# Second MLP matmul: ordering and placement of the SP queue's reloads of activation tiles into the rotating operand slots

A Trainium2 kernel in raw Bass, reviewed for correctness before it was run.

## The reference

~~~python
import math
import jax, jax.numpy as jnp
from jax import lax
import numpy as np
D_MODEL = 1024
BATCH = 1
SEQ = 1024
DEPTH = 2
HEAD_DIM = 64
Q_HEADS = 8
KV_HEADS = 2
GROUP = Q_HEADS // KV_HEADS
ATTN_WIDTH = Q_HEADS * HEAD_DIM
KV_WIDTH = KV_HEADS * HEAD_DIM
WINDOW = 128
BLOCK = 128
POOL_WIDTH = D_MODEL - ATTN_WIDTH
POOL_WINDOWS = (2, 4, 8, 16)
POOL_GROUPS = len(POOL_WINDOWS)
POOL_GC = POOL_WIDTH // POOL_GROUPS
EVEN_IN = ATTN_WIDTH + 2 * KV_WIDTH + ATTN_WIDTH + POOL_WIDTH + POOL_WIDTH
EVEN_MIX = ATTN_WIDTH + POOL_WIDTH
CONV_WIDTH = D_MODEL
CONV_K = 31
ODD_IN = 3 * CONV_WIDTH
EPS = 1e-6
NEG = -1e30
N_EVEN = (DEPTH + 1) // 2
N_ODD = DEPTH // 2
def rms_norm(x, g):
    xf = x.astype(jnp.float32)
    y = xf * lax.rsqrt(jnp.mean(xf * xf, axis=-1, keepdims=True) + EPS)
    return (y * g.astype(jnp.float32)).astype(x.dtype)
def alibi_slopes(n):
    return jnp.exp2(-8.0 * jnp.arange(1, n + 1, dtype=jnp.float32) / n)
def sliding_window_attention(q, k, v, sinks):
    B, S, _ = q.shape
    nb = S // BLOCK
    q = q.reshape(B, nb, BLOCK, KV_HEADS, GROUP, HEAD_DIM)
    k = k.reshape(B, nb, BLOCK, KV_HEADS, HEAD_DIM)
    v = v.reshape(B, nb, BLOCK, KV_HEADS, HEAD_DIM)
    kpad = jnp.zeros_like(k[:, :1])
    vpad = jnp.zeros_like(v[:, :1])
    kk = jnp.concatenate([jnp.concatenate([kpad, k[:, :-1]], axis=1), k], axis=2)
    vv = jnp.concatenate([jnp.concatenate([vpad, v[:, :-1]], axis=1), v], axis=2)
    scores = jnp.einsum('bnqkgd,bnskd->bnkgqs', q, kk).astype(jnp.float32) * (HEAD_DIM ** -0.5)
    qi = jnp.arange(BLOCK)[:, None] + BLOCK
    sj = jnp.arange(2 * BLOCK)[None, :]
    dist = qi - sj
    key_pos = jnp.arange(nb)[:, None, None] * BLOCK + sj[None] - BLOCK
    valid = (dist >= 0)[None] & (dist < WINDOW)[None] & (key_pos >= 0)
    slopes = alibi_slopes(Q_HEADS).reshape(KV_HEADS, GROUP)
    bias = -slopes[:, :, None, None] * dist.astype(jnp.float32)
    scores = jnp.where(valid[None, :, None, None], scores + bias, NEG)
    sink = sinks.astype(jnp.float32).reshape(KV_HEADS, GROUP)[None, None, :, :, None, None]
    mx = jnp.maximum(jnp.max(scores, axis=-1, keepdims=True), sink)
    p = jnp.exp(scores - mx)
    p = p / (jnp.sum(p, axis=-1, keepdims=True) + jnp.exp(sink - mx))
    out = jnp.einsum('bnkgqs,bnskd->bnqkgd', p.astype(vv.dtype), vv)
    return out.reshape(B, S, ATTN_WIDTH)
def multiscale_pool(u, pool_w, pool_scale):
    B, S, _ = u.shape
    uf = u.astype(jnp.float32).reshape(B, S, POOL_GROUPS, POOL_GC)
    cs = jnp.concatenate([jnp.zeros_like(uf[:, :1]), jnp.cumsum(uf, axis=1)], axis=1)
    t = jnp.arange(S)[:, None]
    win = jnp.array(POOL_WINDOWS, dtype=jnp.int32)[None, :]
    lo = jnp.maximum(t + 1 - win, 0)
    cnt = (t + 1 - lo).astype(jnp.float32)
    lower = cs[:, lo, jnp.arange(POOL_GROUPS)[None, :]]
    pooled = (cs[:, 1:] - lower) / cnt[None, :, :, None] - uf
    y = jnp.einsum('bsgc,gcd->bsgd', pooled, pool_w.astype(jnp.float32))
    y = y * pool_scale.astype(jnp.float32).reshape(POOL_GROUPS, POOL_GC)
    return y.reshape(B, S, POOL_WIDTH).astype(u.dtype)
def even_mixer(h, w_in, sinks, pool_w, pool_scale, w_out):
    proj = h @ w_in
    splits = np.cumsum([ATTN_WIDTH, KV_WIDTH, KV_WIDTH, ATTN_WIDTH, POOL_WIDTH]).tolist()
    q, k, v, ga, u, gb = jnp.split(proj, splits, axis=-1)
    ya = sliding_window_attention(q, k, v, sinks).astype(h.dtype) * jax.nn.silu(ga)
    yb = multiscale_pool(u, pool_w, pool_scale) * jax.nn.silu(gb)
    return jnp.concatenate([ya, yb], axis=-1) @ w_out
def odd_mixer(h, w_in, dw_w, dw_b, ln_g, ln_b, w_out):
    proj = h @ w_in
    a, b, gate = jnp.split(proj, [CONV_WIDTH, 2 * CONV_WIDTH], axis=-1)
    glu = a * jax.nn.sigmoid(b)
    conv = lax.conv_general_dilated(
        glu, dw_w.astype(glu.dtype), window_strides=(1,), padding=[(CONV_K - 1, 0)],
        dimension_numbers=('NWC', 'WIO', 'NWC'), feature_group_count=CONV_WIDTH)
    cf = conv.astype(jnp.float32) + dw_b.astype(jnp.float32)
    mu = jnp.mean(cf, axis=-1, keepdims=True)
    var = jnp.mean(jnp.square(cf - mu), axis=-1, keepdims=True)
    cn = (cf - mu) * lax.rsqrt(var + EPS) * ln_g.astype(jnp.float32) + ln_b.astype(jnp.float32)
    y = jax.nn.silu(cn).astype(h.dtype) * jax.nn.silu(gate)
    return y @ w_out
def first_inputs(seed: int = 0) -> dict:
    key = jax.random.key(seed)
    ks = jax.random.split(key, 16)
    f32 = jnp.float32
    nrm = lambda k, shape, s: jax.random.normal(k, shape, f32) * s
    return {
        'x': nrm(ks[0], (BATCH, SEQ, D_MODEL), 1.0),
        'pre_norm': 1.0 + nrm(ks[1], (DEPTH, D_MODEL), 0.05),
        'post_norm': 1.0 + nrm(ks[2], (DEPTH, D_MODEL), 0.05),
        'a_w_in': nrm(ks[3], (N_EVEN, D_MODEL, EVEN_IN), D_MODEL ** -0.5),
        'a_sinks': nrm(ks[4], (N_EVEN, Q_HEADS), 0.5),
        'b_pool_w': nrm(ks[5], (N_EVEN, POOL_GROUPS, POOL_GC, POOL_GC), POOL_GC ** -0.5),
        'b_pool_scale': 1.0 + nrm(ks[6], (N_EVEN, POOL_WIDTH), 0.1),
        'ab_w_out': nrm(ks[7], (N_EVEN, EVEN_MIX, D_MODEL), EVEN_MIX ** -0.5),
        'c_w_in': nrm(ks[8], (N_ODD, D_MODEL, ODD_IN), D_MODEL ** -0.5),
        'c_dw_w': nrm(ks[9], (N_ODD, CONV_K, 1, CONV_WIDTH), CONV_K ** -0.5),
        'c_dw_b': nrm(ks[10], (N_ODD, CONV_WIDTH), 0.02),
        'c_ln_g': 1.0 + nrm(ks[11], (N_ODD, CONV_WIDTH), 0.05),
        'c_ln_b': nrm(ks[12], (N_ODD, CONV_WIDTH), 0.02),
        'c_w_out': nrm(ks[13], (N_ODD, CONV_WIDTH, D_MODEL), CONV_WIDTH ** -0.5),
    }
def first_block(x, pre_norm, post_norm, a_w_in, a_sinks, b_pool_w, b_pool_scale, ab_w_out,
              c_w_in, c_dw_w, c_dw_b, c_ln_g, c_ln_b, c_w_out):
    for layer in range(DEPTH):
        h = rms_norm(x, pre_norm[layer])
        if layer % 2 == 0:
            i = layer // 2
            y = even_mixer(h, a_w_in[i], a_sinks[i], b_pool_w[i], b_pool_scale[i], ab_w_out[i])
        else:
            i = layer // 2
            y = odd_mixer(h, c_w_in[i], c_dw_w[i], c_dw_b[i], c_ln_g[i], c_ln_b[i], c_w_out[i])
        x = x + rms_norm(y, post_norm[layer])
    return x
DEPTH_2 = 1
N_META = 16
D_MIX = D_MODEL
D_ATTN = D_MIX // 2
N_ATTN_HEADS = D_ATTN // HEAD_DIM
D_CONV = D_MIX - D_ATTN
N_CONV_GROUPS = D_CONV // HEAD_DIM
CONV_WIDTH_2 = 3
D_FF = 4 * D_MODEL
Q_BLOCK = 128
EPS_2 = 1e-5
NEG_INF = -1e30
D_IN_PROJ = 3 * D_ATTN + N_ATTN_HEADS + 3 * D_CONV
def rms_norm_2(x, g):
    xf = x.astype(jnp.float32)
    y = xf * lax.rsqrt(jnp.mean(xf * xf, axis=-1, keepdims=True) + EPS_2)
    return (y * g.astype(jnp.float32)).astype(x.dtype)
def head_rms_norm(y, n_groups, g):
    b, l, c = y.shape
    yf = y.astype(jnp.float32).reshape(b, l, n_groups, c // n_groups)
    yf = yf * lax.rsqrt(jnp.mean(yf * yf, axis=-1, keepdims=True) + EPS_2)
    return (yf.reshape(b, l, c) * g.astype(jnp.float32)).astype(y.dtype)
def forgetting_attention(q, k, v, log_f):
    L = q.shape[1]
    cum = jnp.cumsum(log_f.astype(jnp.float32), axis=1).transpose(0, 2, 1)
    scale = HEAD_DIM ** -0.5
    n_blocks = (L - N_META) // Q_BLOCK
    bounds = [(0, N_META)] + [(N_META + i * Q_BLOCK, N_META + (i + 1) * Q_BLOCK)
                              for i in range(n_blocks)]
    outs = []
    for lo, hi in bounds:
        qb, kb, vb = q[:, lo:hi], k[:, :hi], v[:, :hi]
        s = jnp.einsum('bqhd,bkhd->bhqk', qb, kb,
                       preferred_element_type=jnp.float32) * scale
        decay = cum[:, :, lo:hi, None] - cum[:, :, None, :hi]
        causal = jnp.arange(hi)[None, :] <= jnp.arange(lo, hi)[:, None]
        s = jnp.where(causal, s + decay, NEG_INF)
        p = jax.nn.softmax(s, axis=-1)
        outs.append(jnp.einsum('bhqk,bkhd->bqhd', p.astype(vb.dtype), vb))
    return jnp.concatenate(outs, axis=1)
def causal_depthwise_conv(u, w):
    L = u.shape[1]
    up = jnp.pad(u, ((0, 0), (CONV_WIDTH_2 - 1, 0), (0, 0)))
    y = w[0] * up[:, 0:L]
    for kk in range(1, CONV_WIDTH_2):
        y = y + w[kk] * up[:, kk:kk + L]
    return y
def second_inputs(seed: int = 0) -> dict:
    key = jax.random.key(seed)
    ks = jax.random.split(key, 14)
    f32 = jnp.float32
    x = jax.random.normal(ks[0], (BATCH, SEQ, D_MODEL), f32)
    meta_tokens = jax.random.normal(ks[1], (N_META, D_MODEL), f32)
    norm_mix_g = 1.0 + 0.02 * jax.random.normal(ks[2], (DEPTH_2, D_MODEL), f32)
    w_in = jax.random.normal(ks[3], (DEPTH_2, D_MODEL, D_IN_PROJ), f32) * D_MODEL ** -0.5
    b_f = (jnp.linspace(1.0, 6.0, N_ATTN_HEADS, dtype=f32)[None, :]
           + 0.1 * jax.random.normal(ks[4], (DEPTH_2, N_ATTN_HEADS), f32))
    conv_w = jax.random.normal(ks[5], (DEPTH_2, CONV_WIDTH_2, D_CONV), f32) * CONV_WIDTH_2 ** -0.5
    out_norm_g = 1.0 + 0.02 * jax.random.normal(ks[6], (DEPTH_2, D_MIX), f32)
    w_out = jax.random.normal(ks[7], (DEPTH_2, D_MIX, D_MODEL), f32) * D_MIX ** -0.5
    norm_mlp_g = 1.0 + 0.02 * jax.random.normal(ks[8], (DEPTH_2, D_MODEL), f32)
    w_ff1 = jax.random.normal(ks[9], (DEPTH_2, D_MODEL, D_FF), f32) * D_MODEL ** -0.5
    w_ff2 = jax.random.normal(ks[10], (DEPTH_2, D_FF, D_MODEL), f32) * D_FF ** -0.5
    final_norm_g = 1.0 + 0.02 * jax.random.normal(ks[11], (D_MODEL,), f32)
    return {"x": x, "meta_tokens": meta_tokens, "norm_mix_g": norm_mix_g, "w_in": w_in,
            "b_f": b_f, "conv_w": conv_w, "out_norm_g": out_norm_g, "w_out": w_out,
            "norm_mlp_g": norm_mlp_g, "w_ff1": w_ff1, "w_ff2": w_ff2,
            "final_norm_g": final_norm_g}
def second_block(x, meta_tokens, norm_mix_g, w_in, b_f, conv_w, out_norm_g, w_out,
              norm_mlp_g, w_ff1, w_ff2, final_norm_g):
    B = x.shape[0]
    meta = jnp.broadcast_to(meta_tokens.astype(x.dtype)[None], (B, N_META, D_MODEL))
    h = jnp.concatenate([meta, x], axis=1)
    L = h.shape[1]
    split_at = [D_ATTN, 2 * D_ATTN, 3 * D_ATTN, 3 * D_ATTN + N_ATTN_HEADS,
                3 * D_ATTN + N_ATTN_HEADS + D_CONV, 3 * D_ATTN + N_ATTN_HEADS + 2 * D_CONV]
    for layer in range(DEPTH_2):
        xn = rms_norm_2(h, norm_mix_g[layer])
        proj = jnp.einsum('bld,de->ble', xn, w_in[layer])
        q, k, v, f_logit, b_gate, c_gate, u = jnp.split(proj, split_at, axis=-1)
        log_f = jax.nn.log_sigmoid(f_logit.astype(jnp.float32) + b_f[layer].astype(jnp.float32))
        hs = (B, L, N_ATTN_HEADS, HEAD_DIM)
        y_attn = forgetting_attention(q.reshape(hs), k.reshape(hs), v.reshape(hs), log_f)
        y_attn = y_attn.reshape(B, L, D_ATTN)
        y_conv = b_gate * causal_depthwise_conv(c_gate * u, conv_w[layer].astype(u.dtype))
        y = jnp.concatenate([head_rms_norm(y_attn, N_ATTN_HEADS, out_norm_g[layer, :D_ATTN]),
                             head_rms_norm(y_conv, N_CONV_GROUPS, out_norm_g[layer, D_ATTN:])],
                            axis=-1)
        h = h + jnp.einsum('ble,ed->bld', y, w_out[layer])
        hn = rms_norm_2(h, norm_mlp_g[layer])
        a = jnp.square(jax.nn.relu(jnp.einsum('bld,df->blf', hn, w_ff1[layer])))
        h = h + jnp.einsum('blf,fd->bld', a, w_ff2[layer])
    h = rms_norm_2(h, final_norm_g)
    return h[:, N_META:]
def setup_inputs(seed=0):
    out = dict(first_inputs(seed))
    for name, value in second_inputs(seed + 1).items():
        if name != "x":
            out[name + "_2"] = value
    return out
def reference(
    x, pre_norm, post_norm, a_w_in, a_sinks, b_pool_w, b_pool_scale, ab_w_out, c_w_in, c_dw_w,
    c_dw_b, c_ln_g, c_ln_b, c_w_out, meta_tokens_2, norm_mix_g_2, w_in_2, b_f_2, conv_w_2,
    out_norm_g_2, w_out_2, norm_mlp_g_2, w_ff1_2, w_ff2_2, final_norm_g_2,
):
    x = first_block(
        x, pre_norm, post_norm, a_w_in, a_sinks, b_pool_w, b_pool_scale, ab_w_out, c_w_in,
        c_dw_w, c_dw_b, c_ln_g, c_ln_b, c_w_out,
    )
    return second_block(
        x, meta_tokens_2, norm_mix_g_2, w_in_2, b_f_2, conv_w_2, out_norm_g_2, w_out_2,
        norm_mlp_g_2, w_ff1_2, w_ff2_2, final_norm_g_2,
    )
_drawn_inputs = setup_inputs
def setup_inputs(seed=0):
    import zlib
    import numpy as np
    out = dict(_drawn_inputs(seed))
    spreads = {}
    factors = {'a_sinks': 3.003,
     'c_ln_b': 3.596,
     'norm_mix_g_2': 3.249,
     'out_norm_g_2': 40.784,
     'norm_mlp_g_2': 12.432,
     'final_norm_g_2': 19.163}
    for name, (base, spread) in spreads.items():
        noise = np.random.default_rng([zlib.crc32(name.encode()), seed]).standard_normal(out[name].shape)
        drawn = base * np.exp(spread * noise) if base else spread * noise
        out[name] = __import__('jax').numpy.asarray(drawn.astype(out[name].dtype))
    for name, factor in factors.items():
        out[name] = (out[name] * factor).astype(out[name].dtype)
    return out
~~~

## The kernel before

This version failed with a semaphore race:

~~~text
SemaphoreRace: SP (I-851) increments semaphore 102:x_in2 from 32 to 48 and is not ordered after Activation (I-15928)'s wait for it >= 32, which can be met by SP (I-837) (incremented it to 32) and also by this update: on hardware the wait may pass after either.
~~~

Parts that the change does not touch are left out, as marked.

~~~python
from contextlib import ExitStack
import concourse.bass as bass
from concourse import mybir
ALU = mybir.AluOpType
ACT = mybir.ActivationFunctionType
AX = mybir.AxisListType
F32 = mybir.dt.float32
F32R = mybir.dt.float32r
BF16 = mybir.dt.bfloat16
I32 = mybir.dt.int32
P = 128
S = 1024
D = 1024
KD = D // P
NB = S // P
HALF = 512
HD = 64
HEADS = 8
GROUP = 4
META = 16
L = META + S
LP = 9 * P
MA = (META + HALF) // 2
DF = 4 * D
TAPS = 31
NEG = -1e30
WINDOWS = (2, 4, 8, 16)
EPS_A, EPS_B = 1e-6, 1e-5
QK_SCALE = HD ** -0.5
# ... lines 30 to 35 left out
C_MLP = C_OUT2 + KD
FG = 4
NG = DF // (FG * P)
C_END = C_MLP + 2 * NG * FG
Q0, K0, V0, U0, GB0, GA0 = 0, 4, 5, 6, 10, 14
OUT0, IN1, OUT1, IN2 = "out0", "in1", "out1", "in2"
N_A, N_B, N_G = "a", "b", "gate"
CONV_GROUPS = ((0, 1, 2, 3, 6, 7), (0, 1, 2, 3, 6, 7))
TAP_GROUPS = ((4, 0), (4, 1))
ADD_GROUP = 5
GLU_ORDER = (4, 5, 0, 1, 2, 3, 6, 7)
TAP_BATCH = (0, 6, 11, 16, 21, 26, TAPS)
ORDER0 = [*range(GB0), *range(GA0, GA0 + 4), *range(GB0, GA0)]
WORDER = [C_IN0 + n for n in ORDER0]
# ... lines 50 to 55 left out
P_GATEA = len(WORDER)
WORDER += [C_IN1 + 3 * g + 2 for g in range(KD)]
P_IN1C = len(WORDER)
LAST_GLU = [(g, n) for g in GLU_ORDER[5:] for n in (1, 0)]
# ... lines 60 to 63 left out
P_GATEB = len(WORDER)
# ... lines 65 to 69 left out
P_KA = len(WORDER)
# ... lines 71 to 73 left out
P_REST = len(WORDER)
REST = [*range(C_IN2 + 8, C_IN2 + 17), *range(C_IN2 + 21, C_IN2 + 25)]
# ... lines 76 to 78 left out
P_MLP = len(WORDER)
# ... lines 80 to 82 left out
NP = NG * FG // 2
WORDER += [FF1[0], FF1[2]]
P_END = len(WORDER)
EARLY = ((0, 1), (1, 1), (0, 2), (1, 2))
PRODUCTS = list(EARLY) + [(n, q) for n in range(2) for q in (5, 6, 7, 4, 3)]
PRODUCTS += [(n, q) for n in range(2, NP) for q in (1, 5, 6, 7, 2, 4, 3)]
MADE = {product: i + 1 for i, product in enumerate(PRODUCTS)}
U2, U3, C22, R22, C11, R11, C21, R21, C12, R12 = range(10)
TAKEN = [(0, t) for t in (U2, U3, C22, R22, C11, R11, C21, R21)] + [(1, C11), (1, R11), (0, C12), (0, R12)]
TAKEN += [(1, t) for t in (U2, U3, C22, R22, C21, R21, C12, R12)]
TAKEN += [(n, t) for n in range(2, NP) for t in (U2, U3, C22, R22, R11, C21, R21, C12, R12)]
TOOK = {taken: i + 1 for i, taken in enumerate(TAKEN)}
SQUARED = [(0, R22), (0, R11), (0, R21), (1, R11), (0, R12)] + [(1, t) for t in (R22, R21, R12)]
SQUARED += [(n, t) for n in range(2, NP) for t in (R22, R11, R21, R12)]
QUARTER = {R11: 0, R12: 1, R21: 2, R22: 3}
SUMS = [(1, 0), (1, 1), (1, 2), (1, 3), (3, 0), (3, 1), (3, 2), (3, 3)] + [(4, k) for k in range(4)]
HIGHS = [(0, 0)] + [o for k in range(1, 5) for o in ((0, k), (1, k - 1))] + [(0, k) for k in range(5, KD)]
HIGHS += [(i, part) for i in (3, 2, 4) for part in range(2)]
LOWS = [(0, 0), (0, 1)] + [o for k in range(2, 6) for o in ((0, k), (1, k - 2))] + [(0, 6), (0, 7)]
LOWS += [(i, part) for i in (3, 2, 4) for part in range(2)]
W_LOWS = [(2, 0), (1, 2), (1, 3), (2, 1)] + [o for n in range(2, NP) for o in ((1, n), (2, n)) if o not in ((1, 2), (1, 3))]
W_LOWS += [(0, i) for i in range(4 * NG * FG)]
ORDER = (1, 5, 6, 7, 2, 4, 3)
PAIRED = ((1, 5), (6, 7), (2, 4), (3,))
NC = NG * FG
TILES = [(0, r) for r in range(7)]
TILES += [(c // FG + (c % FG > 0), r) for c in range(1, NC) for r in ((6,), (0, 1), (2, 3), (4, 5))[c % FG]
          if c // FG + (c % FG > 0) < NG]
COPIES = [(0, 2), (1, 2)] + [(n, 1) for n in range(NP)]
JOBS = [(OUT0, k, 0) for k in range(KD)] + [(OUT0, k, 1) for k in range(KD)]
# ... lines 113 to 122 left out
JOB = {job: n for n, job in enumerate(JOBS)}
ADDS = [P_IN1A + n for n in range(10, 16)] + [P_IN1B + n for n in range(10)] + [P_GATEA + n for n in range(8)]
# ... lines 125 to 130 left out
USE = {C_IN0 + n: USE0 + i for i, n in enumerate(ORDER0)}
USE.update({c: USE0 + 18 + n for n, c in enumerate(REST)})
USE.update({C_OUT2 + n: USE0 + 18 + len(REST) + n for n in range(KD)})
USE_MLP = USE0 + 18 + len(REST) + KD
X_IN0, X_OUT0, X_IN1, X_OUT1, X_IN2, X_MLP = 0, (8, 16), (24, 32), (40, 56), (48, 64), 72
G_PRE0, G_POST0, G_PRE1, G_POST1, G_DWB, G_LNG, G_LNB, G_MIX, G_OUTN, G_MLP = range(10)
NGAIN = 10
NW = 3
N_PRE0, N_MLP = range(2)
H_POST0, H_PRE1, H_LN, H_POST1, H_MIX = range(5)
LA = LB = 264
SQ_BANK = {(0, H_POST0): 6, (0, H_PRE1): 6, (0, H_LN): 6, (0, H_POST1): 5, (0, H_MIX): 5,
           (1, H_POST0): 5, (1, H_PRE1): 6, (1, H_LN): 7, (1, H_POST1): 7, (1, H_MIX): 7}
ADD_BANK = {(0, H_POST0): 7, (1, H_POST0): 7, (0, H_POST1): 6, (1, H_POST1): 4}
SCALED_BANKS = {(0, H_PRE1): (6, 7), (1, H_PRE1): (6, 7), (0, H_MIX): (5, 6), (1, H_MIX): (6, 7)}
GATED_BANKS = ((5, 6), (6, 7))
# ... lines 147 to 159 left out
def build(nc, x, meta, weights, gains, taps, pool_w, pool_scale, conv_w, b_f, sinks, final_g, out):
    with ExitStack() as ctx:
# ... lines 162 to 172 left out
        X = fixed("X", [P, KD, S])
        o_xh = top[0]
        o_xl = o_xh + KD * L * 4
        XHM = fixed("XHM", [P, KD, L], F32R)
        XLM = fixed("XLM", [P, KD, L], F32R)
        XH, XL = XHM[:, :, META:], XLM[:, :, META:]
        o_wl = top[0]
        WRAW = fixed("WRAW", [P, NW, D])
        WL = at("WL", [P, NW, D], o_wl, F32R)
        WH = fixed("WH", [P, NW, D], F32R)
        o_rb = top[0] + 4 * META
        RBM = fixed("RBM", [P, L])
        RB = RBM[:, META:]
        IDENT = fixed("IDENT", [P, P])
        GROUPS = fixed("GROUPS", [P, P])
        IDENTB = fixed("IDENTB", [P, P], BF16)
        MASKB = fixed("MASKB", [P, P], BF16)
        COLSEL = fixed("COLSEL", [P, 15])
        o_rowsel = top[0]
        ROWSEL = fixed("ROWSEL", [8, 8, P])
        GAINS = fixed("GAINS", [P, NGAIN, KD])
        PSCALE = fixed("PSCALE", [P, 4])
        CONVW = fixed("CONVW", [P, 4, 3])
        BF = fixed("BF", [8, 1])
        SINKS = fixed("SINKS", [P, HEADS])
        EPS = fixed("EPS", [P, 2])
        o_dist = top[0]
        DIST = fixed("DIST", [P, 2 * P])
        INVC = fixed("INVC", [P, 16])
        o_rt = top[0]
        RT = fixed("RT", [8, P])
        RR = fixed("RR", [8, P])
        SMALL = fixed("SMALL", [P, 96])
        area = top[0]
        assert area + 75904 <= nc.sbuf_usable_end, (area, nc.sbuf_usable_end)
        XTOK = at("XTOK", [P, NB, D], area)
        SQ = at("SQ", [P, 2, S], area + 61440)
        SSUM = at("SSUM", [P, S], area + 61440 + 8192)
        P0 = at("P0", [P, 18, S], area)
        PW = at("PW", [P, 4, P], area + 73728)
        VT0 = at("VT0", [P, NB, P], o_x)
        BIAS = at("BIAS", [P, HEADS, 2 * P], o_x + 4096)
# ... lines 215 to 217 left out
        PAD = [at(f"PAD{n}", [P, 16 + S], o_x + 14336 + 4160 * n) for n in range(2)]
        XD0 = nc.dram_tensor("x_kept0", (P, KD, S), F32, kind="Internal").ap()
        G1 = at("G1", [P, KD, TAPS - 1 + S], area)
        YG = at("YG", [P, KD, S], area + 33728)
        SQH = at("SQH", [P, 2, 2, HALF], area + 66496)
        SSUMH = (RBM[:, 0:HALF], RBM[:, HALF:S])
        RTH = (RT, RR)
        TAPW = at("TAPW", [P, KD, TAPS], area + 74688)
        ONES = at("ONES", [P, P], o_dist)
        XMT = G1[0:META, 1, TAPS - 1:]
        K2 = at("K2", [P, 4, L], area + 16896)
        KL2 = at("KL2", [P, 4, L], area + 16896, F32R)
        CU = G1[:, 0:4, 0:L]
        Q2 = at("Q2", [P, 4, S], area + 33536)
        QL2 = at("QL2", [P, 4, S], area + 33536, F32R)
        VF = [at(f"VF{n}", [P, L], area + 49920 + 4160 * n) for n in range(2)]
        T2 = [at(f"T2_{n}", [P, L], area + 49920 + 4160 * n) for n in range(2)]
        CUMH = at("CUMH", [8, L], area + 58240, F32R)
        CUML = at("CUML", [8, L], area + 54080, F32R)
        KH2 = at("KH2", [P, L], o_x + 27648, F32R)
        QH2 = at("QH2", [P, S], area + 49920, F32R)
        MXH = at("MXH", [8, P], o_rt, F32R)
        MXL = at("MXL", [8, P], o_rt + 512, F32R)
        o_m = (area + 58240, o_xh + 25600)
        KE = [[at(f"KE{r}{e}", [P, LP], o_m[r] + 4608 * e, F32R) for e in range(2)] for r in range(2)]
        QE = [[at(f"QE{r}{e}", [P, S], o_m[r] + 9216 + 4096 * e, F32R) for e in range(2)] for r in range(2)]
        o_s = (o_xh, o_xh + 12800)
        KK = [at(f"KK{e}", [P, LP], o_s[e], F32R) for e in range(2)]
        QQ = [at(f"QQ{e}", [P, S], o_s[e] + 4608, F32R) for e in range(2)]
        QM = [at("QM0", [P, S], o_rb, F32R), at("QM1", [P, S], o_s[1] + 8704, F32R)]
        VX = at("VX", [P, NB + 1, 4, 3 * HD], o_x)
# ... lines 249 to 252 left out
        HN = at("HN", [P, P], o_dist + 512, F32R)
        HSCALE = at("HSCALE", [P, 2], o_dist + 1024)
        YH = at("YH", [P, 4, L], area + 16896, F32R)
        YL = at("YL", [P, 4, S], area + 33536, F32R)
        CVH = at("CVH", [P, 4, S], o_xh + 49152, F32R)
        CVL = at("CVL", [P, 4, TAPS - 1 + S], area, F32R)[:, :, 0:L]
        XD = nc.dram_tensor("x_kept", (P, KD, S), F32, kind="Internal").ap()
        CUMD = nc.dram_tensor("cum_rows", (HEADS, 2, L), F32, kind="Internal").ap()
        XSH = at("XSH", [P, 4, HALF], o_xh, F32R)
        XSL = at("XSL", [P, 4, HALF], o_xh + 8192, F32R)
        XKH = at("XKH", [P, 4, S], o_xh + 16384, F32R)
        XKL = at("XKL", [P, 4, S], o_xh + 32768, F32R)
        o_t = {1: (area + 49920, area + 58112), 2: (area, area + 8192), 3: (area + 66304, area + 16384),
               4: (o_xh + 49152, o_xh + 57344)}
        TS = {i: at(f"TS{i}", [P, 4, HALF], o_t[i][0]) for i in o_t}
        TL = {i: at(f"TL{i}", [P, 4, HALF], o_t[i][0], F32R) for i in o_t}
        TH = {i: at(f"TH{i}", [P, 4, HALF], o_t[i][1], F32R) for i in o_t}
        STAGE = at("STAGE", [P, 4, HALF], area + 24576)
        o_set = (area + 32768, o_x + 8192)
        WS = [at(f"WS{e}", [P, 4, HALF], o_set[e]) for e in range(2)]
        WSL = [at(f"WSL{e}", [P, 4, HALF], o_set[e], F32R) for e in range(2)]
        WSH = [at(f"WSH{e}", [P, 4, HALF], o_set[e] + 8192, F32R) for e in range(2)]
# ... lines 275 to 278 left out
        TOUT = {2: at("TOUT2", [P, HALF], o_x + 24576), 3: at("TOUT3", [P, HALF], o_x + 28672),
# ... lines 280 to 282 left out
        AD = nc.dram_tensor("inner", (NG, 7, P, 2, HALF), F32, kind="Internal").ap()
        HKEPT = nc.dram_tensor("h_kept", (P, KD, S), F32, kind="Internal").ap()
        o_op = (o_xh, o_xh + 8192, area + 49920, area + 58112, area, area + 8192, area + 16384, o_xh + 16384,
                o_xh + 24576, o_xh + 32768, o_xh + 40960, area + 66304)
        OPR = [at(f"OPR{n}", [P, 2, HALF], o) for n, o in enumerate(o_op)]
        OPL = [at(f"OPL{n}", [P, 2, HALF], o, F32R) for n, o in enumerate(o_op)]
        OPH = [at(f"OPH{n}", [P, 2, HALF], o + 4096, F32R) for n, o in enumerate(o_op)]
        o_v = (area + 32768, area + 40960)
        VS = [at(f"VS{e}", [P, 4, 2, P], o) for e, o in enumerate(o_v)]
        VSL = [at(f"VSL{e}", [P, 4, 2, P], o, F32R) for e, o in enumerate(o_v)]
        VSH = [at(f"VSH{e}", [P, 4, 2, P], o + 4096, F32R) for e, o in enumerate(o_v)]
        o_acc = ([o_xh + 49152 + 4096 * n for n in range(4)], [o_x + 4096 * n for n in range(4)],
                 [o_x + 14336 + 4096 * n for n in range(4)], [o_x + 28672, area + 24576, area + 28672, o_xh + 63488])
        ACC = [[at(f"ACC{j}_{n}", [P, (S, S, S, HALF)[n]], o) for n, o in enumerate(o_acc[j])] for j in range(FG)]
        HT = [at(f"HT{n}", [P, HALF], o_rb + 2048 * n) for n in range(2)]
        GFIN = at("GFIN", [P, D], o_xh + 24576)
        OT = at("OT", [P, 4, D], o_xh + 28672)
        OSQ = at("OSQ", [P, D], o_xh + 45056)
        PS = ctx.enter_context(nc.psum_tensor("PS", [P, 8 * HALF], F32))
# ... lines 302 to 311 left out
        def sem(name):
            return ctx.enter_context(nc.semaphore(name))
# ... lines 314 to 424 left out
        ff_copied = sem("ff_copied")
        a_hi = sem("a_hi")
        a_split = sem("a_split")
        o_ready = sem("o_ready")
        stored = [sem(f"stored{n}") for n in range(4)]
        block = ctx.enter_context(nc.Block())
        I_C, I_B, I_F, I_V, I_K, I_Q = 0, 8, 12, 13, 17, 21
        UNITS0 = 2 * NB
        PAIRS = HEADS // 2
        UNITS2 = (((0,), (1,), (2, 3, 4)), ((0,), (1,), (2,), (3,), (4,), (5,), (6, 7, 8)))
        PER_HEAD = sum(len(half) for half in UNITS2)
        NU = HEADS * PER_HEAD
# ... lines 437 to 449 left out
        MAXES = {}
# ... lines 451 to 453 left out
        TURNS = {2 * PER_HEAD * (c - 1) + n: 2 * c + e for c in range(1, PAIRS) for e, n in ((0, 16), (1, 25))}
        W_DONE = [(psum_full, USE0 + c + 1) for c in range(P_OUT0[0])]
# ... lines 456 to 466 left out
        V = (C1[0], C2, C1[1])
# ... lines 468 to 477 left out
        def w_low(*which):
            return P_END + W_LOWS.index(which) + 1
        def x_high(*which):
            return X_MLP + HIGHS.index(which) + 1
        def x_low(*which):
            return X_MLP + LOWS.index(which) + 1
        BANKS = ({1: 2, 2: 2, 5: 4, 3: 4, 6: 5, 7: 6, 4: 6}, {1: 3, 2: 3, 5: 1, 3: 1, 6: 7, 7: 0, 4: 0})
        def product_bank(n, q):
            return bank((0, 1)[n] if n < 2 and q == 2 else BANKS[n % 2][q])
        BANK2 = {1: 4, 5: 5, 6: 2, 7: 3, 2: 0, 4: 1, 3: 7}
        LOW_BANK = 6
        def made2(c, q):
            return len(PRODUCTS) + 7 * c + ORDER.index(q) + 1
        def accumulated(c, q):
            return USE_MLP + 4 * c + next(i for i, qs in enumerate(PAIRED) if q in qs) + 1
        def acc(j, q):
            n = next(i for i, qs in enumerate(PAIRED) if q in qs)
            half = PAIRED[n].index(q)
            return ACC[j][n][:, half * HALF:(half + 1) * HALF]
        def op_slot(g, r):
# ... lines 498 to 506 left out
        def tiles_at(c):
            gr = c // FG + (c % FG > 0)
            return [(gr, r) for r in ((6,), (0, 1), (2, 3), (4, 5))[c % FG] if gr < NG]
        T_OUT = len(SUMS)
        H_OUT = len(SUMS) + 4 * NP
        S_OUT = 2 + 4 * NP
        TAKES = len(TAKEN)
# ... lines 514 to 552 left out
        def _(sp):
# ... lines 554 to 558 left out
                    sp.wait_ge(*W_DONE[p - NW])
                sp.dma_start(WRAW[:, u, :], weights[WORDER[p]]).then_inc(w_in[u], 16)
            def keep_x(k):
                if k == 0:
                    sp.wait_ge(x_split, X_IN2[1] + KD)
                sp.dma_start(XD[:, k, :], X[:, k, :]).then_inc(x_kept, 16)
            def keep_cum():
                sp.wait_ge(cum_hi, 1)
                sp.dma_start(CUMD[:, 0, :], CUMH[:].bitcast(F32)).then_inc(cum_kept, 16)
                sp.wait_ge(cum_lo, 1)
                sp.dma_start(CUMD[:, 1, :], CUML[:].bitcast(F32)).then_inc(cum_kept, 16)
                sp.wait_ge(cum_kept, 32)
            def extended(c):
                r = c % 2
                sp.wait_ge(ext_init, 2 if r == 0 else 5)
                sp.wait_ge(cum_kept, 32)
                sp.wait_ge(kq_hi, 2 * c + 2)
                if c >= 2:
                    sp.wait_ge(s2_full, 2 * PER_HEAD * (c - 1))
                for e in range(2):
                    own, first = slice(HD * e, HD * (e + 1)), HD * (1 - e)
                    sp.dma_start(KE[r][e][own, 0:L].bitcast(F32), KH2[own, :].bitcast(F32)).then_inc(ext_in[r], 16)
                    sp.dma_start(QE[r][e][own, :].bitcast(F32), QH2[own, :].bitcast(F32)).then_inc(ext_in[r], 16)
                    sp.dma_start(KE[r][e][first:first + 2, 0:L].bitcast(F32), CUMD[2 * c + e]).then_inc(ext_in[r], 16)
            def slots(h):
                c, e = divmod(h, 2)
                own, other = slice(HD * e, HD * (e + 1)), slice(HD * (1 - e), HD * (2 - e))
                sp.wait_ge(kq_lo, 2 * c + 2)
                if c >= 1:
                    sp.wait_ge(s2_full, PER_HEAD * (h - 1))
                else:
                    sp.wait_ge(psum_full, USE[C_OUT2])
                sp.dma_start(KK[e][own, 0:L].bitcast(F32), KH2[own, :].bitcast(F32)).then_inc(slot_in[e], 16)
                sp.dma_start(KK[e][other, 0:L].bitcast(F32), KL2[own, c, :].bitcast(F32)).then_inc(slot_in[e], 16)
                if h >= 1:
                    slot_queries(sp, h)
            def max_rows(h):
                e = h % 2
                first = HD * (1 - e) + 2
                if h >= 2:
                    sp.wait_ge(s2_full, PER_HEAD * (h - 1))
                else:
                    sp.wait_ge(ext_init, 2 if h == 0 else 4)
                sp.wait_ge(m2_hi, h + 1)
                sp.dma_start(QM[e][first:first + 1, :].bitcast(F32).rearrange("p (a b) -> p a b", a=NB), MXH[:].bitcast(F32))\
                    .then_inc(mrow_in[e], 16)
                sp.wait_ge(m2_lo, h + 1)
                sp.dma_start(QM[e][first + 1:first + 2, :].bitcast(F32).rearrange("p (a b) -> p a b", a=NB), MXL[:].bitcast(F32))\
                    .then_inc(mrow_in[e], 16)
            load(0)
            sp.wait_ge(x_in[NB - 1], 16)
            for p in range(1, P_IN2B + 6):
                load(p)
                if 6 <= p < 10:
                    sp.wait_ge(squared, KD)
                    sp.wait_ge(x_split, X_IN0 + KD)
                    sp.dma_start(XD0[:, 2 * p - 12:2 * p - 10, :], X[:, 2 * p - 12:2 * p - 10, :]).then_inc(x_kept, 16)
                k = p - P_OUT0[0] - 3
                if 0 <= k < KD:
                    if k == 0:
                        sp.wait_ge(x_kept, 16 * 4)
                        sp.wait_ge(ya_ready, UNITS0)
                    sp.dma_start(X[:, k, :], XD0[:, k, :]).then_inc(x_back, 16)
            for p in range(P_IN2B + 6, P_REST + 10):
                load(p)
                if p < P_IN2B + 6 + KD:
                    keep_x(p - P_IN2B - 6)
            keep_cum()
            for p in range(P_REST + 10, P_OUT2):
                load(p)
            extended(0)
            sp.wait_ge(kq_lo, 2)
            sp.dma_start(QM[0][0:HD, :].bitcast(F32), QL2[0:HD, 0, :].bitcast(F32)).then_inc(slot_in[0], 16)
            load(P_OUT2)
            load(P_OUT2 + 1)
            max_rows(0)
            load(P_OUT2 + 2)
            for c in range(PAIRS):
                slots(2 * c)
                if c >= 1:
                    max_rows(2 * c)
                slots(2 * c + 1)
                if c + 1 < PAIRS:
                    extended(c + 1)
                max_rows(2 * c + 1)
            sp.wait_ge(pv_done, NU)
            sp.dma_start(X[:, 0:4, :], XD[:, 0:4, :]).then_inc(x_back, 16)
            sp.dma_start(X[:, 4:8, :], XD[:, 4:8, :]).then_inc(x_back, 16)
            for p in range(P_OUT2 + 3, P_END):
                load(p)
            def made(n, q):
                if n >= 0:
                    sp.wait_ge(ff_made, MADE[n, q])
            def load_c1(n):
                made(n - 2, 2)
                sp.dma_start(WRAW[:, C1[n % 2], :], weights[FF1[2 * n]]).then_inc(w_in[C1[n % 2]], 16)
            def load_c2(n):
                made(n - 2, 4)
                sp.dma_start(c2_raw(n), weights[FF1[2 * n + 1]]).then_inc(w_in[c2_slot(n)], 16)
            def load_s3(n):
                made(n - 2, 7)
                sp.dma_start(WS[n % 2][:, 2, :], weights[FF1[2 * n]][:, 0:HALF]).then_inc(sa_in[n % 2], 16)
            def load_s4(n):
                made(n - 2, 3)
                sp.dma_start(WS[n % 2][:, 3, :], weights[FF1[2 * n]][:, HALF:]).then_inc(s4_in[n % 2], 16)
            sp.wait_ge(psum_full, USE_MLP)
            load_c2(0)
            load_s3(0)
            load_s4(0)
            load_c1(2)
            load_c1(3)
            sp.wait_ge(x_kept, 16 * (4 + 2 * KD))
            sp.wait_ge(t_sum, len(SUMS))
            load_c2(1)
            load_s3(1)
            load_s4(1)
            for n in range(2, NP):
                load_s3(n)
                if n >= 4:
                    load_c1(n)
                load_c2(n)
                load_s4(n)
            def made_v(c, q):
                sp.wait_ge(ff_made, made2(c, q))
            def load_op(gr, r):
                sp.dma_start(OPR[op_slot(gr, r)][:], AD[gr, r]).then_inc(op_in(r), 16)
            def kept(gr):
                for q in (0, 2, 3):
                    sp.wait_ge(stored[q], 16 * (2 * gr + 2))
                sp.wait_ge(stored[1], 64 * (2 * gr + 2))
            def load_v(i):
                if i >= 3:
                    made_v(i - 3, 4)
                sp.dma_start(WRAW[:, V[i % 3], :], weights[FF2[i]]).then_inc(w_in[V[i % 3]], 16)
            def load_h(m):
                j, n = m // 5, m % 5
                e, half = {0: (0, 0), 1: (1, 0), 2: (1, 1), 4: (0, 1)}[n]
                free = m - 2 if n == 4 else m - 1
                sp.wait_ge(ff_took, TOOK[NP - 1, R12])
                if free > 0:
                    sp.wait_ge(t_sum, H_OUT + free)
                t = 0 if n in (0, 2) else 1
                sp.dma_start(HT[t][:], HKEPT[:, 2 * j + e, tokens(half)]).then_inc(x_in[t], 16)
            made(NP - 2, 2)
            load_v(0)
            made(NP - 2, 4)
            load_v(1)
            kept(1)
            made(NP - 1, 1)
            load_op(0, 0)
            load_op(0, 1)
            made(NP - 1, 5)
            load_op(0, 2)
            load_op(0, 3)
            made(NP - 1, 6)
            load_op(0, 4)
            load_op(0, 5)
            made(NP - 1, 7)
            load_op(0, 6)
            load_op(1, 4)
            made(NP - 1, 2)
            load_v(2)
            made(NP - 1, 3)
            for r in range(4):
                load_op(1, r)
            for i in range(3, NC):
                load_v(i)
                gr = (i - 2) // FG + 1
                if i % FG == 1 and i > FG and i // FG < NG:
                    made_v(i - 2, 1)
                    load_op(i // FG, 5)
                    made_v(i - 2, 5)
                    load_op(i // FG, 6)
                if i % FG == 2 and gr >= 2 and gr < NG:
                    kept(gr)
                    for r in range(5):
                        made_v(FG * (gr - 2) + 3, ORDER[r + 2])
                        load_op(gr, r)
                m = i - FG - 1
                if 0 <= m < 20 and m % 5 != 3:
                    load_h(m)
            sp.dma_start(GFIN[:], final_g).then_inc(small_in, 16)
            for b in range(NB):
                sp.wait_ge(o_ready, b + 1)
                sp.dma_start(out[b * P:(b + 1) * P, :], OT[:, b % 4, :]).then_inc(stored[b % 4], 16)
            for n in range(4):
                sp.wait_ge(stored[n], (64 if n == 1 else 16) * NP + 16 * (NB // 4))
        @block.gpsimd
        def _(pool):
            made = Signal(consts)
            def const(ins):
                pool.wait_ge(made.sem, made.by(ins))
            g = nc.gpsimd
            const(g.memset(IDENT[:], 0.0))
            const(g.affine_select(out=IDENT[:], in_=IDENT[:], compare_op=ALU.not_equal, fill=1.0, base=0,
                                  pattern=[[-1, P]], channel_multiplier=1))
            const(g.memset(COLSEL[:], 0.0))
            const(g.memset(COLSEL[:, 7:8], 1.0))
            const(g.memset(ROWSEL[:], 0.0))
            const(g.affine_select(out=ROWSEL[:], in_=ROWSEL[:], compare_op=ALU.not_equal, fill=1.0, base=0,
                                  pattern=[[-1, 8], [0, P]], channel_multiplier=1))
            const(g.memset(RBM[:, 0:META], 1.0))
            const(g.memset(EPS[:, 0:1], EPS_A))
            const(g.memset(EPS[:, 1:2], EPS_B))
            const(g.memset(GROUPS[:], 0.0))
            const(g.memset(GROUPS[0:HD, 0:HD], 1.0))
            const(g.memset(GROUPS[HD:P, HD:P], 1.0))
            const(g.tensor_copy(IDENTB[:], IDENT[:]))
            const(g.memset(MASKB[:], 0.0))
            const(g.affine_select(out=MASKB[:], in_=MASKB[:], compare_op=ALU.is_ge, fill=NEG, base=0,
                                  pattern=[[-1, P]], channel_multiplier=1))
            for t in range(16):
                const(g.memset(INVC[:, t:t + 1], 1.0 / (t + 1)))
            const(g.iota(DIST[:], pattern=[[8, 2 * P]], base=-8 * P, channel_multiplier=-8,
                         allow_small_or_imprecise_dtypes=True))
            const(g.affine_select(out=DIST[:], in_=DIST[:], compare_op=ALU.is_ge, fill=NEG, base=P,
                                  pattern=[[-1, 2 * P]], channel_multiplier=1))
            const(g.affine_select(out=DIST[:], in_=DIST[:], compare_op=ALU.is_ge, fill=NEG, base=-1,
                                  pattern=[[1, 2 * P]], channel_multiplier=-1))
            def high(p):
                u = p % NW
                if p >= NW:
                    pool.wait_ge(*W_DONE[p - NW])
                g.dma_start(WH[:, u, :], weights[WORDER[p]]).then_inc(w_hi[u], 16)
            def low(p):
                u, n = p % NW, p // NW + 1
                pool.wait_ge(w_in[u], 16 * n)
                pool.wait_ge(w_hi[u], 16 * n)
                g.tensor_tensor(WL[:, u, :], WRAW[:, u, :], WH[:, u, :].bitcast(F32), ALU.subtract)\
                    .then_inc(w_ready, 1)
            inited = Signal(sem_init)
            def init(ins):
                pool.wait_ge(inited.sem, inited.by(ins))
            def ones_and_zeros(t, e):
                first = HD * (1 - e)
                t = t[first:first + HD, :]
                init(g.memset(t.bitcast(F32), 0.0))
                return g.affine_select(out=t, in_=t.bitcast(F32), compare_op=ALU.is_ge, fill=1.0, base=-2, pattern=[[0, S]],
                                       channel_multiplier=1)
            def init_extended(r):
                for e in range(2):
                    first = HD * (1 - e)
                    init(g.memset(KE[r][e][:, L:LP].bitcast(F32), 0.0))
                    init(g.memset(KE[r][e][first:first + HD, :].bitcast(F32), 1.0))
                    init(ones_and_zeros(QE[r][e], e))
            def init_slot(e):
                init(g.memset(KK[e][:, L:LP].bitcast(F32), 0.0))
                if e == 1:
                    init(ones_and_zeros(QM[e], e))
            def initialized(n):
                g.memset(SMALL[:, 95:96], 0.0).then_inc(ext_init, 1)
                pool.wait_ge(ext_init, 1 + n)
            def diagonals(b):
                if b == 0:
                    pool.wait_ge(taps_in, 16)
                    pool.wait_ge(h_new[0], KD)
                if b == 6:
                    pool.wait_ge(h_new[0], 2 * KD)
                if b >= 2:
                    pool.wait_ge(taps_run, b - 1)
                (c, h), part = TAP_GROUPS[b // 6], b % 6
                for i in range(TAP_BATCH[part], TAP_BATCH[part + 1]):
                    j = taps_of(h)[i]
                    g.tensor_scalar(diagonal(b, i - TAP_BATCH[part]), IDENT[:], TAPW[:, c, j:j + 1], None, ALU.mult)\
                        .then_inc(diag_ready, 1)
            def add_tap(n):
                h, i = n // (TAPS - 1), n % (TAPS - 1) + 1
                pool.wait_ge(tap_product, TAPS * h + i + 1)
                if i >= 2:
                    pool.wait_ge(tap_added, n)
                dst = SSUMH[1] if i < TAPS - 1 else G1[:, ADD_GROUP, conv_out(h)]
                g.tensor_tensor(dst, SSUMH[1], SQH[:, 1, i % 2, :], ALU.add).then_inc(tap_added, 1)
            BUILT = {P_IN1A + 4: (0,), P_IN1A + 6: (1,), P_IN1A + 11: (2,), P_IN1A + 13: (3,), P_IN1A + 15: (4,),
                     P_IN1B + 1: (5,), P_GATEB + 6: (6, 7), P_IN2A + 2: range(8, 12)}
            def made(n, q):
                if n >= 0:
                    pool.wait_ge(ff_made, MADE[n, q])
            def high_c1(n):
                made(n - 2, 2)
                g.dma_start(WH[:, C1[n % 2], :], weights[FF1[2 * n]]).then_inc(w_hi[C1[n % 2]], 16)
            def low_c1(n):
                u = C1[n % 2]
                pool.wait_ge(w_in[u], c1_count(n))
                pool.wait_ge(w_hi[u], c1_count(n))
                g.tensor_tensor(WL[:, u, :], WRAW[:, u, :], WH[:, u, :].bitcast(F32), ALU.subtract)\
                    .then_inc(w_ready, 1)
            def high_c2(n):
                made(n - 2, 4)
                g.dma_start(c2_high(n), weights[FF1[2 * n + 1]][:, HALF:]).then_inc(w_hi[c2_slot(n)], 16)
# ... lines 848 to 905 left out
            high_c2(0)
            pool.wait_ge(t_sum, SUMS.index((3, 2)) + 1)
            g.tensor_tensor(rows(TS[2], slice(0, 3)), rows(TS[3], slice(0, 3)), X[:, 0:3, 0:HALF], ALU.add)\
                .then_inc(ff_sum, 1)
            pool.wait_ge(t_sum, SUMS.index((3, 3)) + 1)
            g.tensor_tensor(TS[2][:, 3, :], TS[3][:, 3, :], X[:, 3, 0:HALF], ALU.add).then_inc(ff_sum, 1)
            sums(0)
# ... lines 913 to 980 left out
        def _(pe):
# ... lines 982 to 1182 left out
            def mean1(h, first, end):
                for i in range(first, end):
# ... lines 1185 to 1187 left out
                    elif (c, h) in TAP_GROUPS:
                        pe.wait_ge(group_ready, TAP_GROUPS.index((c, h)) + 1)
                    else:
                        pe.wait_ge(cf_ready[h], CONV_GROUPS[h].index(c) + 1)
                    m = nc.tensor.matmul(bank(5), ONES[:], G1[:, c, conv_out(h)], start=i == 0, stop=i == KD - 1,
                                         skip_group_check=True)
# ... lines 1194 to 1410 left out
            def product(n, q):
# ... lines 1412 to 1420 left out
                elif q == 2:
                    if n < 2:
                        pe.wait_ge(evacuated, USE_MLP)
                    else:
                        pe.wait_ge(ff_copied, COPIES.index((n, 1)) + 1)
                    w = (WH[:, C1[e], HALF:], WL[:, C1[e], HALF:])
                    x = (XKH[:, :, 0:HALF], XKL[:, :, 0:HALF])
# ... lines 1428 to 1483 left out
            def product_v(c, q):
                gr, e, u = c // FG, c % 2, V[c % 3]
                r = ORDER.index(q)
                pe.wait_ge(w_ready, w_low(0, 4 * c + {1: 0, 5: 1, 6: 1, 7: 2, 2: 2, 4: 3, 3: 3}[q]))
                if c % FG == 0:
                    pe.wait_ge(a_split, 2 * TILES.index((gr, r)) + 2)
                if c >= 1:
                    pe.wait_ge(evacuated, accumulated(c - 1, q))
                elif q in (1, 5, 6):
                    took(NP - 2, R12)
                else:
                    took(NP - 1, R11 if q == 7 else R12)
                x = op_slot(gr, r)
                for a in range(2):
                    if q in (1, 2, 4):
# ... lines 1499 to 1566 left out
        def _(act):
# ... lines 1568 to 1942 left out
            def gained_hi(k):
                act.wait_ge(t_sum, SUMS.index((1, k)) + 1)
                nc.scalar.activation(TH[1][:, k, :], TS[1][:, k, :], ACT.Copy).then_inc(x_hi, 1)
            for k in range(KD):
# ... lines 1947 to 1962 left out
            def sums_hi(i):
                for part in range(2):
                    if i == 2:
                        act.wait_ge(ff_sum, 2)
                    else:
                        act.wait_ge(t_sum, SUMS.index((i, 2 * part + 1)) + 1)
                    two = slice(2 * part, 2 * part + 2)
                    nc.scalar.activation(rows(TH[i], two), rows(TS[i], two), ACT.Copy).then_inc(x_hi, 1)
# ... lines 1971 to 1985 left out
            def square_kept(n, t):
# ... lines 1987 to 1989 left out
                if t != R12:
                    act.wait_ge(squared, KD * (N_MLP + 1) + SQUARED.index((n, t)) + 1)
                    act.dma_start(AD[n // 2, {R11: 0, R21: 4, R22: 6}[t]][:, n % 2, :], rows_of(n, q)).then_inc(stored[q], 16)
            def sums_kept(n):
                for i, (r, t) in enumerate(((3, TOUT[3][:]), (1, STAGE[:, 1, :]), (2, TOUT[2][:]), (5, TOUT[4][:]))):
                    act.wait_ge(t_sum, T_OUT + 4 * n + i + 1)
                    act.dma_start(AD[n // 2, r][:, n % 2, :], t).then_inc(stored[1], 16)
            def tile_hi(gr, r):
                i, x = TILES.index((gr, r)), op_slot(gr, r)
                act.wait_ge(op_in(r), op_count(gr, r))
                nc.scalar.activation(OPH[x][:], OPR[x][:], ACT.Copy).then_inc(x_hi, 1)
                for a in range(2):
                    if i == 0 and a == 0:
                        act.wait_ge(ff_took, TOOK[NP - 2, R12])
                    else:
                        act.wait_ge(a_split, 2 * i + a)
                    nc.scalar.copy(bank(LOW_BANK), OPR[x][:, a, :]).then_inc(a_hi, 1)
            def sums_v_hi(i):
                for h in range(2):
# ... lines 2009 to 2041 left out
            for c in range(1, NC):
                if c + 1 < NC:
                    sums_v_hi(c + 1)
                for gr, r in tiles_at(c):
                    tile_hi(gr, r)
            for b in range(NB):
                act.wait_ge(turned, 2 + b + 1)
# ... lines 2049 to 2057 left out
        def _(dve):
# ... lines 2059 to 2246 left out
            def conv(h, g, first=0, end=TAPS):
                acc = bank(7)
                for i in range(first, end):
# ... lines 2250 to 2257 left out
                    else:
                        v.scalar_tensor_tensor(out=src, in0=src, scalar=tap, in1=acc, op0=ALU.mult,
                                               op1=ALU.add).then_inc(cf_ready[h], 1)
                        dve.wait_ge(cf_ready[h], CONV_GROUPS[h].index(g) + 1)
            def mids(h, between=None):
                dve.wait_ge(mu_sum, h + 1)
# ... lines 2264 to 2625 left out
            def take_product(n, t):
# ... lines 2627 to 2632 left out
                if t == U2:
                    made(6)
                    dve.wait_ge(ff_copied, COPIES.index((n, 1)) + 1)
                    ins = v.tensor_tensor(SUM2[:], SUM2[:], from_bank(6), ALU.add)
                elif t == U3:
# ... lines 2638 to 2646 left out
                elif t == C11:
                    dve.wait_ge(ff_copied, COPIES.index((n, 2)) + 1)
                    ins = v.tensor_tensor(from_bank(2), STAGE[:, n, :], bank(BANKS[n][1]), ALU.add)
                elif t == C21:
# ... lines 2651 to 2669 left out
            def sums_out(n):
                r11, r12, r21, r22 = (rows_of(n, q) for q in range(4))
                dve.wait_ge(squared, KD * (N_MLP + 1) + SQUARED.index((n, R12)) + 1)
                if n >= 1:
                    dve.wait_ge(stored[1], 64 * n)
# ... lines 2675 to 2679 left out
                v.tensor_tensor(TOUT[4][:], r21, TOUT[2][:], ALU.subtract).then_inc(t_sum, 1)
            def tile_lo(gr, r):
                i, x = TILES.index((gr, r)), op_slot(gr, r)
                for a in range(2):
                    dve.wait_ge(a_hi, 2 * i + a + 1)
                    v.tensor_tensor(OPL[x][:, a, :], bank(LOW_BANK), OPH[x][:, a, :].bitcast(F32),
                                    ALU.subtract).then_inc(a_split, 1)
# ... lines 2687 to 2720 left out
            for n, t in TAKEN:
                if n == NP - 1 and t in (R22, R11, C21, C12):
                    tile_lo(0, (R22, R11, C21, C12).index(t))
                take_product(n, t)
                if t == R12 and n < NP - 1:
# ... lines 2726 to 2768 left out
def kernel(**inputs):
# ... lines 2770 to 2809 left out
    for name, t in arrays.items():
        arrays[name] = t = np.ascontiguousarray(t)
        args.append(nc.dram_tensor(name, t.shape, mybir.dt.from_np(t.dtype), kind="ExternalInput").ap())
    args.append(nc.dram_tensor("out", (S, D), F32, kind="ExternalOutput").ap())
# ... lines 2814 to 2817 left out
~~~

## The change

The second feed-forward product streams seven activation tiles per group from DRAM through twelve operand slots, with one DMA semaphore per tile index `r` reused by every group. The change makes each tile load of group `gr >= 1` wait until ScalarE has begun copying out the same tile of the previous group. The semaphore then cannot move on while ScalarE may still be waiting for the earlier count. The early load of tile (1, 4) joins the other four group-1 loads after the last product of the first matmul, so that its new wait does not hold up `load_v(2)`.

~~~diff
--- before.py
+++ after.py
@@ -680,8 +680,10 @@
                 load_s4(n)
             def made_v(c, q):
                 sp.wait_ge(ff_made, made2(c, q))
             def load_op(gr, r):
+                if gr >= 1:
+                    sp.wait_ge(a_hi, 2 * TILES.index((gr - 1, r)) + 1)
                 sp.dma_start(OPR[op_slot(gr, r)][:], AD[gr, r]).then_inc(op_in(r), 16)
             def kept(gr):
                 for q in (0, 2, 3):
                     sp.wait_ge(stored[q], 16 * (2 * gr + 2))
@@ -714,13 +716,12 @@
             load_op(0, 4)
             load_op(0, 5)
             made(NP - 1, 7)
             load_op(0, 6)
-            load_op(1, 4)
             made(NP - 1, 2)
             load_v(2)
             made(NP - 1, 3)
-            for r in range(4):
+            for r in range(5):
                 load_op(1, r)
             for i in range(3, NC):
                 load_v(i)
                 gr = (i - 2) // FG + 1
~~~

## The check

The check is the build for the chip, then a run in the instruction-level simulator with its race detector on. The run must end, and the outputs must be finite and agree with the reference within bounds. The ways it can end:

A. it passes
B. a data race: two accesses to the same memory (SBUF, PSUM or DRAM) that nothing orders, a PSUM bank conflict among them
C. a semaphore race: a wait that different increments can meet, or an increment or clear that is not ordered with a wait and can change what the wait sees
D. deadlock or hang: instructions wait on each other for ever, whether the build finds the cycle, the simulator stops, or the run times out
E. NaN or inf turns up in an output or on the way
F. wrong values: finite, but they differ from the reference by more than the check allows
G. a read of memory that was never written or still holds another tile's data, or an access out of bounds
H. the build refuses the kernel: no space, an operand or instruction that the hardware rules do not allow, or a check of the builder such as low-precision accumulation
I. the chip stops the program with an error

## The review, before the run

**The reported race.** The SP instructions from `load_op(0, 0)` to `load_op(1, 0)`, waits included, span exactly I-837 to I-851. So `op_in(0)` is `x_in2`: group 0 raises it to 32 and group 1 to 48. The Trainium skill's DMA page says two in-flight DMAs sharing a semaphore can satisfy a wait before the first has landed, so the report is a real fault.

- In `tile_hi`, ScalarE waits `op_in(r)`, runs the activation, then does two copies, each with `.then_inc(a_hi, 1)`.
- For tile index i the first copy brings `a_hi` to 2i+1, which can only follow the `op_in(r)` wait in program order.
- SP now waits for `2 * TILES.index((gr - 1, r)) + 1`, exactly that value. All seven `r` and all groups 1 to 7 pass through `load_op`.
- `(gr - 1, r)` is always in `TILES`: seven entries for group 0, then c = 1 to 28 give all seven for each of groups 1 to 7.

**`a_hi` as a new SP wait.** In the visible code only `tile_hi` increments it, by in-order ScalarE copies. SP already waits on `ff_made` from PE in the same way, so this adds no kind of wait that has not already run.

**Deadlock, start-up.** After `made(NP - 1, 3)` SP needs `a_hi` at 1, 3, 5, 7 and 9.
- The value 9 is the first copy of tile (0, 4), which needs `a_split >= 8`, so `tile_lo(0, 3)`. VectorE runs that before taking C12 of the last pair.
- All PE products of that pair are finished, and all group-0 tiles and V loads 0 to 2 are already issued.
- Nothing visible before tile (0, 4) needs a group-1 tile or `load_v(3)`.
- Leaving (1, 4) where it was would have held `load_v(2)` behind `a_hi >= 9`; the move avoids that.

**Deadlock, steady state.** At i = 6, group 2 needs tiles (1, 0) to (1, 4), indices 7 to 11, so `a_hi` from 15 to 23.
- ScalarE reaches (1, 4) at c = 3, after `sums_v_hi(4)`; `load_v(4)` is two trips back. It also needs `a_split >= 22`, so `tile_lo(1, 3)`, a c = 2 tile.
- `load_h(1)` now sits behind this wait, but it already followed `made_v(3, 3)`, which needs all of c = 2 accumulated.
- At i = 5, tiles (1, 5) and (1, 6) need 11 and 13. `made_v(3, 1)` implies product c = 0 ran, which needed every group-0 tile split.
- Later groups repeat this shift by four trips.

**Slots.** The guards fit slot (7·gr + r) mod 12. `load_op(gr, 5)` follows product (4gr-1, 1), which frees tile (gr-1, 0). The i % 4 == 2 loads free tiles r+2 of group gr-2. Tiles (1, 0) to (1, 4) take slots 7 to 11; slot 11 is the `TS[3]` area, free after product 7 and now loaded later still. Delaying a load cannot break these guards.

**DRAM tiles.** `kept(gr)` still precedes every load of its group, with 16 per quarter and 64 for the four sums per pair.

**HT loads.** `load_h` waits on `H_OUT + free`. This orders each reuse of `x_in[0]` and `x_in[1]` after the VectorE add that consumed the previous load, if VectorE counts one add per m.

**Tail.** `GFIN`, `OT` and `OSQ` overlay slots 8 to 10, whose last tiles are (6, 2) to (6, 4), used through c = 27. SP has passed `made_v(28, 4)` by then.

**Numerics, shapes, dtypes.** The arithmetic is untouched.

**Least trust.** The place that deserves least trust is everything after the old stop, which that run did not validate: `sums_v_hi`, the V weight sums, the accumulation and the tail. Their bodies are largely left out, as are `op_in`, `op_count` and `op_slot`. A second fault there would most likely be another ordering gap.

Chances: A 63%, B 9%, C 9%, D 7%, E 2%, F 6%, G 2%, H 1%, I 1%.

Forecast: A.

## The result

The version passed the check. It also gave the right result on a Trainium2 chip.

## Why

**The tool message fixes the fault.** SP I-851 raised `x_in2` from 32 to 48 while ScalarE's wait for 32 was not ordered before it. Counting one instruction per wait and per DMA from `load_op(0, 0)` at I-837 puts `load_op(1, 0)` at I-851. So `x_in2` is the semaphore that `op_in(0)` gives, shared by group 0 and group 1. SP's nearest guard before that load was `made(NP - 1, 3)`, a count from the matmuls. It does not show that ScalarE had passed `act.wait_ge(op_in(r), op_count(gr, r))`.

**The new wait names the right event.** In `tile_hi`, ScalarE waits on `op_in(r)`, runs one activation, then two copies that each end in `.then_inc(a_hi, 1)`. In the visible code only these copies raise `a_hi`. Tile index i therefore brings it to 2i+1 and 2i+2, and the value 2i+1 can appear only after that tile's `op_in` wait has passed. SP now runs `sp.wait_ge(a_hi, 2 * TILES.index((gr - 1, r)) + 1)` before each load of group 1 to 7.

Small slips here would matter; neither of these was run.
- Without the `+ 1`, tile (0, 0) gives a wait for 0, which is no wait. Every other tile's wait is met by the second copy of the tile before it, ahead of the `op_in` wait that needs protecting.
- With `(gr, r)` for `(gr - 1, r)`, SP's wait stands before its own DMA, and ScalarE's `op_in` wait stands before the copy that SP wants. SP would wait for ScalarE and ScalarE for SP.

**The slot guards are a different condition.** Twelve operand slots and seven tiles per group give two different periods. For r = 0 to 4 in groups 2 and up, `made_v(FG * (gr - 2) + 3, ORDER[r + 2])` frees a tile of group gr-2. The semaphore's last user is a tile of group gr-1. For (1, 5) and (1, 6) the new wait is already implied: `made_v(3, 1)` means product c = 0 has run, and that needed `a_split` at 14, hence `a_hi` at 14, above the required 11 and 13.

**Start-up does not lock.** After `made(NP - 1, 3)`, SP needs `a_hi` at 1, 3, 5, 7 and 9. The value 9 is the first copy of (0, 4). It needs `a_split` at 8, which `tile_lo(0, 3)` supplies ahead of C12 of the last pair. All group-0 tiles and V loads 0 to 2 stand earlier in SP's code.

**Steady state does not lock.** On trip i = 6, SP needs `a_hi` up to 23, the first copy of (1, 4). ScalarE reaches that tile at c = 3 after `sums_v_hi(4)`, and `load_v(4)` is issued two trips earlier. The tile's own load stands before the loop.

**The move of (1, 4).** In its old place the new wait would have stood before `load_v(2)`, holding it until `a_hi` reached 9. The later place is also safe for memory: the load moves past more finished products, `load_v(2)` and four loads into other slots.

**What the evidence does not settle.** The two edits were run together only. The first run stopped at one race, so it does not show whether other `r` or later groups raced too. Whether the old place of (1, 4) with the new wait would lock, or only lose time, was not run. The bodies that feed the second product are partly left out; for them the pass is the evidence.

## On a chip

This version also gave the right result on a Trainium2 chip, which a simulator pass alone would have left open. One right run says little about a semaphore race, because the Trainium skill's DMA page describes shared-semaphore waits that pass before all the data has landed; the ordering argument rests on the code and on the race detector's pass.

## The review in hindsight

The forecast was right. The deciding step was to match the reported instructions to `load_op(0, 0)` and `load_op(1, 0)`, and then to show that the first copy of tile index i "brings `a_hi` to 2i+1, which can only follow the `op_in(r)` wait in program order". That closes the race for all seven `r` and all later groups, not just for the semaphore the message named.

The second useful step was to treat the new wait as a possible deadlock. The review worked through 1 to 9 at start-up, 11 and 13 on trip 5, and 15 to 23 on trip 6. For start-up and trip 6 it found the supplying tile and the loads it needed ahead of the wait in SP's code; for trip 5 it showed that `made_v(3, 1)` already implies that the group-0 tiles were split. It also gave the reason for moving (1, 4).

The part it trusted least, everything after the old stop, ran clean. Keeping some chance there was fair, since the failing run had not validated it.

## What to carry to other kernels

When several DMAs in turn reuse one semaphore and a consumer waits for each count, check that each new one is ordered after the consumer has passed its wait for the previous count, or after the previous DMA has landed. A guard that frees the destination buffer is a different condition, above all when buffers and semaphores rotate with different periods. An increment by the waiting engine on an instruction after the wait can carry that order; check what else raises that semaphore, and verify the exact count, since one less may be met before the wait. When a wait is added to an in-order queue, list what stands behind it and check that the engine it waits for needs none of that first.
